# Reworked tail of the MoE stage: last pair's final down projection, scatter, final norm and output stores

A Trainium2 kernel in raw Bass, reviewed for correctness before it was run.

## The reference

~~~python
import math
import jax, jax.numpy as jnp
from jax import lax
import numpy as np
D_MODEL = 1024
BATCH = 1
SEQ = 256
DEPTH = 1
D_RNN = 1024
RNN_BLOCKS = 16
RNN_BLOCK = D_RNN // RNN_BLOCKS
CONV_W = 4
RGLRU_C = 8.0
N_HEADS = 8
HEAD_DIM = 64
V_DIM = 2 * HEAD_DIM
ATT_QK = N_HEADS * 2 * HEAD_DIM
ATT_V = N_HEADS * V_DIM
Q_BLOCK = 128
N_BRANCH = 2
D_IN = 2 * D_RNN + 2 * ATT_QK + ATT_V + N_BRANCH * D_MODEL
NUM_BUCKETS = 32
MAX_EXACT = NUM_BUCKETS // 2
MAX_DISTANCE = 128
N_EXPERTS = 32
TOP_K = 4
D_FF = D_MODEL
SWIGLU_LIMIT = 7.0
SWIGLU_ALPHA = 1.702
MOE_BLOCK = 128
EPS = 1e-6
NEG_INF = -1e30
kernel_name = 'hybrid_rglru_diffattn_moe_block'
def rms_norm(x, g):
    xf = x.astype(jnp.float32)
    y = xf * lax.rsqrt(jnp.mean(xf * xf, axis=-1, keepdims=True) + EPS)
    return (y * g.astype(jnp.float32)).astype(x.dtype)
def lambda_init(layer):
    return 0.8 - 0.6 * math.exp(-0.3 * layer)
def rel_bucket(q_pos, k_pos):
    n = jnp.maximum(q_pos[:, None] - k_pos[None, :], 0)
    nf = jnp.maximum(n, MAX_EXACT).astype(jnp.float32)
    large = MAX_EXACT + (jnp.log(nf / MAX_EXACT) / math.log(MAX_DISTANCE / MAX_EXACT) * (NUM_BUCKETS - MAX_EXACT)).astype(jnp.int32)
    large = jnp.minimum(large, NUM_BUCKETS - 1)
    return jnp.where(n < MAX_EXACT, n, large)
def _lru_combine(c1, c2):
    a1, b1 = c1
    a2, b2 = c2
    return a1 * a2, a2 * b1 + b2
def rglru_branch(xr, gate, conv_w, conv_b, w_a, b_a, w_x, b_x, lru_lambda):
    B, S, _ = xr.shape
    xc = lax.conv_general_dilated(xr, conv_w[:, None, :].astype(xr.dtype), window_strides=(1,), padding=[(CONV_W - 1, 0)], dimension_numbers=('NWC', 'WIO', 'NWC'), feature_group_count=D_RNN) + conv_b
    xb = xc.reshape(B, S, RNN_BLOCKS, RNN_BLOCK)
    r = jax.nn.sigmoid(jnp.einsum('bsnc,ncd->bsnd', xb, w_a) + b_a).reshape(B, S, D_RNN)
    i = jax.nn.sigmoid(jnp.einsum('bsnc,ncd->bsnd', xb, w_x) + b_x).reshape(B, S, D_RNN)
    log_a = -RGLRU_C * r.astype(jnp.float32) * jax.nn.softplus(-lru_lambda.astype(jnp.float32))
    a = jnp.exp(log_a)
    mult = jnp.sqrt(-jnp.expm1(2.0 * log_a))
    u = mult * (i * xc).astype(jnp.float32)
    _, h = lax.associative_scan(_lru_combine, (a, u), axis=1)
    return h.astype(xr.dtype) * jax.nn.gelu(gate, approximate=True)
def diff_attention(q, k, v, lam, lam_init, subln_g, rel_table):
    B, S = q.shape[0], q.shape[1]
    qt = q.transpose(3, 0, 2, 1, 4)
    kt = k.transpose(3, 0, 2, 1, 4)
    vt = v.transpose(0, 2, 1, 3)
    k_pos = jnp.arange(S, dtype=jnp.int32)
    scale = HEAD_DIM ** -0.5
    def block(blk):
        start = blk * Q_BLOCK
        qb = lax.dynamic_slice_in_dim(qt, start, Q_BLOCK, axis=3)
        q_pos = start + jnp.arange(Q_BLOCK, dtype=jnp.int32)
        bias = rel_table[rel_bucket(q_pos, k_pos)].transpose(2, 0, 1).astype(jnp.float32)
        mask = k_pos[None, :] <= q_pos[:, None]
        s = jnp.einsum('nbhqd,nbhkd->nbhqk', qb, kt).astype(jnp.float32) * scale + bias
        p = jax.nn.softmax(jnp.where(mask, s, NEG_INF), axis=-1)
        w = p[0] - lam * p[1]
        return jnp.einsum('bhqk,bhkd->bhqd', w.astype(v.dtype), vt)
    o = lax.map(block, jnp.arange(S // Q_BLOCK, dtype=jnp.int32))
    o = o.transpose(1, 0, 3, 2, 4).reshape(B, S, N_HEADS, V_DIM)
    o = rms_norm(o, subln_g) * (1.0 - lam_init)
    return o.reshape(B, S, ATT_V)
def moe_ffn(h, w_router, b_router, w_gate_e, b_gate_e, w_up_e, b_up_e, w_down_e, b_down_e):
    B, S, D = h.shape
    T = B * S
    TK = T * TOP_K
    xt = h.reshape(T, D)
    logits = (xt @ w_router + b_router).astype(jnp.float32)
    top_val, top_idx = lax.top_k(logits, TOP_K)
    weights = jax.nn.softmax(top_val, axis=-1)
    flat_e = top_idx.reshape(-1)
    flat_tok = jnp.arange(TK, dtype=jnp.int32) // TOP_K
    flat_w = weights.reshape(-1)
    order = jnp.argsort(flat_e)
    s_e, s_tok, s_w = flat_e[order], flat_tok[order], flat_w[order]
    counts = jnp.bincount(flat_e, length=N_EXPERTS)
    starts = jnp.cumsum(counts) - counts
    padded = (counts + MOE_BLOCK - 1) // MOE_BLOCK * MOE_BLOCK
    ends_p = jnp.cumsum(padded)
    starts_p = ends_p - padded
    dest = starts_p[s_e] + (jnp.arange(TK, dtype=jnp.int32) - starts[s_e])
    n_blocks = TK // MOE_BLOCK + N_EXPERTS
    P = n_blocks * MOE_BLOCK
    slot_tok = jnp.full((P,), T, dtype=jnp.int32).at[dest].set(s_tok)
    slot_w = jnp.zeros((P,), jnp.float32).at[dest].set(s_w)
    block_expert = jnp.minimum(jnp.searchsorted(ends_p, jnp.arange(n_blocks, dtype=jnp.int32) * MOE_BLOCK, side='right'), N_EXPERTS - 1)
    x_slots = xt.at[slot_tok].get(mode='fill', fill_value=0).reshape(n_blocks, MOE_BLOCK, D)
    def expert_block(args):
        xb, e = args
        g = xb @ w_gate_e[e] + b_gate_e[e]
        u = xb @ w_up_e[e] + b_up_e[e]
        g = jnp.minimum(g, SWIGLU_LIMIT)
        u = jnp.clip(u, -SWIGLU_LIMIT, SWIGLU_LIMIT)
        act = (u + 1.0) * (g * jax.nn.sigmoid(SWIGLU_ALPHA * g))
        return act @ w_down_e[e] + b_down_e[e]
    y_slots = lax.map(expert_block, (x_slots, block_expert)).reshape(P, D)
    y = jnp.zeros((T, D), h.dtype).at[slot_tok].add(slot_w[:, None].astype(h.dtype) * y_slots, mode='drop')
    return y.reshape(B, S, D)
def setup_inputs(seed: int = 0) -> dict:
    key = jax.random.key(seed)
    ks = jax.random.split(key, 32)
    L = DEPTH
    def nrm(k, shape, scale):
        return jax.random.normal(k, shape, jnp.float32) * scale
    a0 = jax.random.uniform(ks[9], (L, D_RNN), jnp.float32, 0.9, 0.999)
    return {
        'x': nrm(ks[0], (BATCH, SEQ, D_MODEL), 1.0),
        'norm_mix_g': 1.0 + nrm(ks[1], (L, D_MODEL), 0.05),
        'w_in': nrm(ks[2], (L, D_MODEL, D_IN), D_MODEL ** -0.5),
        'conv_w': nrm(ks[3], (L, CONV_W, D_RNN), CONV_W ** -0.5),
        'conv_b': nrm(ks[4], (L, D_RNN), 0.02),
        'w_rg_a': nrm(ks[5], (L, RNN_BLOCKS, RNN_BLOCK, RNN_BLOCK), RNN_BLOCK ** -0.5),
        'b_rg_a': nrm(ks[6], (L, RNN_BLOCKS, RNN_BLOCK), 0.02),
        'w_rg_x': nrm(ks[7], (L, RNN_BLOCKS, RNN_BLOCK, RNN_BLOCK), RNN_BLOCK ** -0.5),
        'b_rg_x': nrm(ks[8], (L, RNN_BLOCKS, RNN_BLOCK), 0.02),
        'lru_lambda': jnp.log(a0) - jnp.log1p(-a0),
        'diff_lambda_q1': nrm(ks[10], (L, HEAD_DIM), 0.1),
        'diff_lambda_k1': nrm(ks[11], (L, HEAD_DIM), 0.1),
        'diff_lambda_q2': nrm(ks[12], (L, HEAD_DIM), 0.1),
        'diff_lambda_k2': nrm(ks[13], (L, HEAD_DIM), 0.1),
        'subln_g': 1.0 + nrm(ks[14], (L, V_DIM), 0.05),
        'rel_bias_table': nrm(ks[15], (NUM_BUCKETS, N_HEADS), 0.3),
        'w_proj_rnn': nrm(ks[16], (L, D_RNN, D_MODEL), D_RNN ** -0.5),
        'w_proj_att': nrm(ks[17], (L, ATT_V, D_MODEL), ATT_V ** -0.5),
        'w_out': nrm(ks[18], (L, D_MODEL, D_MODEL), D_MODEL ** -0.5),
        'norm_ffn_g': 1.0 + nrm(ks[19], (L, D_MODEL), 0.05),
        'w_router': nrm(ks[20], (L, D_MODEL, N_EXPERTS), D_MODEL ** -0.5),
        'b_router': nrm(ks[21], (L, N_EXPERTS), 0.01),
        'w_gate_e': nrm(ks[22], (L, N_EXPERTS, D_MODEL, D_FF), D_MODEL ** -0.5),
        'b_gate_e': nrm(ks[23], (L, N_EXPERTS, D_FF), 0.02),
        'w_up_e': nrm(ks[24], (L, N_EXPERTS, D_MODEL, D_FF), D_MODEL ** -0.5),
        'b_up_e': nrm(ks[25], (L, N_EXPERTS, D_FF), 0.02),
        'w_down_e': nrm(ks[26], (L, N_EXPERTS, D_FF, D_MODEL), D_FF ** -0.5),
        'b_down_e': nrm(ks[27], (L, N_EXPERTS, D_MODEL), 0.02),
        'norm_final_g': 1.0 + nrm(ks[28], (D_MODEL,), 0.05),
    }
def reference(x, norm_mix_g, w_in, conv_w, conv_b, w_rg_a, b_rg_a, w_rg_x, b_rg_x, lru_lambda, diff_lambda_q1, diff_lambda_k1, diff_lambda_q2, diff_lambda_k2, subln_g, rel_bias_table, w_proj_rnn, w_proj_att, w_out, norm_ffn_g, w_router, b_router, w_gate_e, b_gate_e, w_up_e, b_up_e, w_down_e, b_down_e, norm_final_g):
    B, S, D = x.shape
    o0 = 0
    o1 = o0 + D_RNN
    o2 = o1 + D_RNN
    o3 = o2 + ATT_QK
    o4 = o3 + ATT_QK
    o5 = o4 + ATT_V
    for l in range(DEPTH):
        h = rms_norm(x, norm_mix_g[l])
        proj = h @ w_in[l]
        xr, gr = proj[..., o0:o1], proj[..., o1:o2]
        q = proj[..., o2:o3].reshape(B, S, N_HEADS, 2, HEAD_DIM)
        k = proj[..., o3:o4].reshape(B, S, N_HEADS, 2, HEAD_DIM)
        v = proj[..., o4:o5].reshape(B, S, N_HEADS, V_DIM)
        gates = jax.nn.sigmoid(proj[..., o5:].reshape(B, S, N_BRANCH, D_MODEL))
        y_rnn = rglru_branch(xr, gr, conv_w[l], conv_b[l], w_rg_a[l], b_rg_a[l], w_rg_x[l], b_rg_x[l], lru_lambda[l])
        lam_init = lambda_init(l)
        lam = (jnp.exp(jnp.sum(diff_lambda_q1[l].astype(jnp.float32) * diff_lambda_k1[l].astype(jnp.float32)))
               - jnp.exp(jnp.sum(diff_lambda_q2[l].astype(jnp.float32) * diff_lambda_k2[l].astype(jnp.float32))) + lam_init)
        y_att = diff_attention(q, k, v, lam, lam_init, subln_g[l], rel_bias_table)
        merged = gates[..., 0, :] * (y_rnn @ w_proj_rnn[l]) + gates[..., 1, :] * (y_att @ w_proj_att[l])
        x = x + merged @ w_out[l]
        hf = rms_norm(x, norm_ffn_g[l])
        x = x + moe_ffn(hf, w_router[l], b_router[l], w_gate_e[l], b_gate_e[l], w_up_e[l], b_up_e[l], w_down_e[l], b_down_e[l])
    return rms_norm(x, norm_final_g)
_drawn_inputs = setup_inputs
def setup_inputs(seed=0):
    import zlib
    import numpy as np
    out = dict(_drawn_inputs(seed))
    spreads = {}
    factors = {'b_rg_a': 20.541,
     'b_rg_x': 14.037,
     'diff_lambda_q1': 4.374,
     'b_gate_e': 6.717,
     'b_up_e': 8.0,
     'b_down_e': 6.354,
     'b_router': 2.73}
    for name, (base, spread) in spreads.items():
        noise = np.random.default_rng([zlib.crc32(name.encode()), seed]).standard_normal(out[name].shape)
        drawn = base * np.exp(spread * noise) if base else spread * noise
        out[name] = __import__('jax').numpy.asarray(drawn.astype(out[name].dtype))
    for name, factor in factors.items():
        out[name] = (out[name] * factor).astype(out[name].dtype)
    return out
~~~

## The kernel before

This version passed the check below.

Parts that the change does not touch are left out, as marked.

~~~python
import math
from contextlib import ExitStack
import numpy as np
import concourse.bass as bass
from concourse import mybir
F32 = mybir.dt.float32
BF16 = mybir.dt.bfloat16
I32 = mybir.dt.int32
ALU = mybir.AluOpType
ACT = mybir.ActivationFunctionType
AX_X = mybir.AxisListType.X
P = 128
D = 1024
KC = D // P
T = 256
TT = T // P
H = 8
HD = 64
VD = 128
RB = 64
NBUCKET = 32
NE = 32
TOPK = 4
JB = 64
JOBS = 52
MORE = JOBS - NE
BODY = 5
RING = 5
CH = 512
NQ = 2
KQ = KC // NQ
DIFFS = 384
EPS = 1e-6
NEG = -1e30
LIMIT = 7.0
SWIGLU_ALPHA = 1.702
RGLRU_C = 8.0
LAM_INIT = 0.8 - 0.6 * math.exp(-0.3 * 0)
GELU_A = 0.044715
GELU_B = math.sqrt(2.0 / math.pi)
V_CONVW, V_CONVB, V_BA, V_BX, V_LAM, V_SUB, V_FFN = 0, 32, 40, 48, 56, 64, 65
NV = 73
MIX = ["xr", "v", "q", "k", "gr", "g0", "g1"]
COLUMN = {"xr": 0, "gr": D, "q": 2 * D, "k": 3 * D, "v": 4 * D, "g0": 5 * D, "g1": 6 * D}
STREAM = [(m, c) for m in MIX + ["prnn", "patt", "out"] for c in range(D // CH)]
UNITS = ([(m, c, b) for m, c in STREAM if m != "out" for b in range(2)]
# ... lines 47 to 49 left out
def units_through(i):
    return max(u for u, (m, c, _) in enumerate(UNITS) if (m, c) == STREAM[i]) + 1
def bucket_onehot():
    out = np.zeros((NBUCKET + 1, DIFFS), np.float32)
    half = NBUCKET // 2
    for m in range(DIFFS):
        n = T - 1 - m
        if n < 0:
            b = NBUCKET
        elif n < half:
            b = n
        else:
            b = min(half + int(math.log(n / half) / math.log(128 / half) * half), NBUCKET - 1)
        out[b, m] = 1.0
    return out
SIGNALS = """gain_loaded gain_turned gain_ready x_loaded_0 x_loaded_1 vectors_loaded
block_diagonals_cleared block_diagonals_loaded onehot_loaded
rel_loaded lambda_vectors_loaded bias_vector_stored bias_tile_loaded router_loaded ffn_norm_loaded
final_norm_loaded
bias_rows_loaded down_biases_loaded x_again_loaded out_stored
identity_ready constants_ready bias_rows_cleared bias_row_terms triangle_ready job_tiles_cleared
x_squared x_ms x_std x_normed vectors_turned vectors_ready norm_turned norm_low_ready norm_high_ready
bias_vector_done bias_vector_ready lambda_sums_ready lambda_exps_ready softplus_in
softplus_exp softplus_ready conv_ready gates_done gates_out decay_ready multiplier_in
multiplier_ready scan_ready gelu_square gelu_in gelu_tanh rnn_ready
scores_done scores_ready exps_done weights_ready weights_turned weights_out head_done head_out
heads_squared heads_summed heads_ms heads_std att_ready merged mixed
unit_done unit_out projection_out router_scaled
mixed_squared mixed_ms mixed_std ffn_turned ffn_low_out ffn_high_out
logits_done top_ready route_exps mask_ready slots_done slot_columns_ready early_selection counts_done overflow_ready ends_done
weight_ready table_turned table_out jobs_ready late_columns_done job_table_ready
result_gained result_squared result_ms result_std result_inverse fin_low fin_high""".split()
JOB_SIGNALS = """selection gathered_low gathered_high input_low input_high expert_onehot gate_done gate_clamped
sigmoid gate_ready up_done up_clamped activation activation_turned activation_out weighted_selection
scatter_turned scatter_ready half_used down_done output_half_out output_out scattered""".split()
def hybrid_block(nc, A, out):
    with ExitStack() as ctx:
        def sb(name, shape, dt=F32):
            return ctx.enter_context(nc.sbuf_tensor(name, shape, dt))
        def sem(name):
            return ctx.enter_context(nc.semaphore(name))
        WG = sb("w_gate_sb", [P, KC, D])
        WU = sb("w_up_sb", [P, KC, D])
        WD = sb("w_down_sb", [P, KC, D])
        wst = WD[:, :, :].rearrange("p a n -> p (a n)").rearrange("p (s k n) -> p s k n", s=2, k=KC)
        arena = sb("arena", [P, 12, 2048])
        def tile(n, a=KC, off=0, size=2048):
            return arena[:, n, off:off + size].rearrange("p (a b) -> p a b", a=a)
        hT = tile(0)
        hn = tile(1, TT)
        oT = tile(1)
        xrT = tile(2)
        xcT = tile(3)
# ... lines 103 to 174 left out
        edge = [ctx.enter_context(nc.psum_tensor(f"bank{i}", [P, 512], F32)) for i in (0, 1)]
        both = [ctx.enter_context(nc.psum_tensor(f"banks{i}", [P, 2, 512], F32)) for i in (2, 4)]
        last = [ctx.enter_context(nc.psum_tensor(f"bank{i}", [P, 512], F32)) for i in (6, 7)]
# ... lines 178 to 183 left out
        scratch = nc.dram_tensor("bias_scratch", (H, DIFFS), F32, kind="Internal").ap()
# ... lines 185 to 188 left out
        dve_order = sem("dve_order")
        def pair_slot(i, x):
            return (6 * i + x) % RING
        def pair_turn(it, i, x):
            return it * (6 * BODY // RING * 16) + 16 * ((6 * i + x) // RING + 1)
        def broadcast(a, shape):
# ... lines 195 to 197 left out
        def _(eng):
# ... lines 199 to 244 left out
            eng.dma_start(tb[:, :, :], shifted).then_inc(s["bias_tile_loaded"], 16)
            def expert_load(m, slot, q, expert):
                rows = D // NQ
                src = A[m][0][expert, q * rows:(q + 1) * rows, :].rearrange("a (p k) n -> p (a k) n", p=P)
                eng.dma_start(ring[slot][:, q * KQ:(q + 1) * KQ, :], src).then_inc(half_loaded[slot][q], 16)
            for i in range(4, len(STREAM)):
                chunk(i)
                if i == 5:
                    eng.wait_ge(s["bias_rows_cleared"], 1)
                    for copy in range(3):
                        rows = slice(copy * NE, (copy + 1) * NE)
                        eng.dma_start(brow[rows, 0, :], A["b_gate_e"][0]).then_inc(s["bias_rows_loaded"], 16)
                        eng.dma_start(brow[rows, 1, :], A["b_up_e"][0]).then_inc(s["bias_rows_loaded"], 16)
                if i == STREAM.index(("gr", 0)):
                    expert_load("w_gate_e", 0, 0, slice(0, 1))
# ... lines 260 to 270 left out
                if i == STREAM.index(("patt", 1)):
# ... lines 272 to 274 left out
                    eng.wait_ge(s["bias_row_terms"], 5)
                    expert_load("w_up_e", 1, 1, slice(0, 1))
                if i == STREAM.index(("out", 1)):
                    expert_load("w_up_e", 3, 1, slice(1, 2))
            for q in range(NQ):
                eng.wait_ge(s["unit_done"], unit("out", 2 * q + 1) + 1)
                expert_load("w_down_e", 4, q, slice(0, 1))
            def expert_of(n):
                e = eng.value_load(jobi[0:1, n:n + 1] if isinstance(n, int) else jobi[0:1, bass.ds(n, 1)], min_val=0, max_val=NE - 1)
                return bass.ds(e, 1)
            def second_down(it, i, expert):
                for q in range(NQ):
                    eng.wait_ge(job["half_used"], it * (10 * BODY) + (10 * i + q + 1))
                    expert_load("w_down_e", pair_slot(i, 5), q, expert)
            def next_pair(it, i, first, second):
                for x, m, expert in ((6, "w_gate_e", first), (7, "w_up_e", first), (8, "w_gate_e", second),
                                     (9, "w_up_e", second), (10, "w_down_e", first)):
                    for q in range(NQ):
                        if x < 9:
                            eng.wait_ge(job["half_used"], it * (10 * BODY) + (10 * i + 2 * (x - 5) + q + 1))
                        elif q == 0:
                            eng.wait_ge(job["half_used"], it * (10 * BODY) + (10 * i + x))
                        else:
                            eng.wait_ge(job["down_done"], it * (2 * BODY) + (2 * i + x - 8))
                        expert_load(m, pair_slot(i, x), q, expert)
            for i in range(BODY):
                second_down(0, i, slice(2 * i + 1, 2 * i + 2))
                next_pair(0, i, slice(2 * i + 2, 2 * i + 3), slice(2 * i + 3, 2 * i + 4))
            eng.wait_ge(s["job_table_ready"], 1)
            more = eng.value_load(jobi[0:1, JOBS + 1:JOBS + 2], min_val=2, max_val=4)
            with eng.Fori(0, more) as n:
                for i in range(BODY):
                    at = n * (2 * BODY) + (2 * BODY + 2 * i)
                    second_down(n + 1, i, expert_of(at + 1))
                    next_pair(n + 1, i, expert_of(at + 2), expert_of(at + 3))
            second_down(more + 1, 0, expert_of(more * (2 * BODY) + (2 * BODY + 1)))
            eng.wait_ge(job["half_used"], more * (10 * BODY) + (10 * BODY + 3))
            eng.dma_start(gfrow, broadcast(A["norm_final_g"], D)).then_inc(s["final_norm_loaded"], 16)
            for t in range(TT):
                for half, ready in enumerate((s["fin_low"], s["fin_high"])):
                    eng.wait_ge(ready, t + 1)
                    eng.dma_start(out[0, t * P:(t + 1) * P, half * CH:(half + 1) * CH],
                                  result[:, t, half * CH:(half + 1) * CH]).then_inc(s["out_stored"], 16)
            eng.wait_ge(s["out_stored"], 16 * 2 * TT)
        @block.gpsimd
        def _(eng):
            eng.memset(ident[:, :], 0.0).then_inc(s["identity_ready"], 1)
            eng.wait_ge(s["identity_ready"], 1)
            eng.affine_select(out=ident[:, :], in_=ident[:, :], compare_op=ALU.not_equal, fill=1.0, base=0,
                              pattern=[[-1, P]], channel_multiplier=1).then_inc(s["identity_ready"], 1)
            eng.wait_ge(s["identity_ready"], 2)
            eng.memset(rel[NBUCKET:NBUCKET + 1, :], NEG).then_inc(s["constants_ready"], 1)
            eng.wait_ge(s["constants_ready"], 1)
            eng.memset(blkd[:, :, :], 0.0).then_inc(s["block_diagonals_cleared"], 1)
            eng.wait_ge(s["block_diagonals_cleared"], 1)
            eng.memset(ones[:, :], 1.0).then_inc(s["constants_ready"], 1)
            eng.wait_ge(s["constants_ready"], 2)
            eng.iota(iota_slot[:, :].rearrange("p (a b) -> p a b", a=2), [[0, 2], [1, JB]], base=1,
                     channel_multiplier=0, allow_small_or_imprecise_dtypes=True).then_inc(s["constants_ready"], 1)
            eng.wait_ge(s["constants_ready"], 3)
            eng.iota(iota_job[:, :], [[1, JOBS]], base=0, channel_multiplier=0,
                     allow_small_or_imprecise_dtypes=True).then_inc(s["constants_ready"], 1)
            eng.wait_ge(s["constants_ready"], 4)
            eng.iota(ecol[:, :], [[1, 1]], base=0, channel_multiplier=1,
                     allow_small_or_imprecise_dtypes=True).then_inc(s["constants_ready"], 1)
            eng.wait_ge(s["constants_ready"], 5)
            eng.memset(brow, 0.0).then_inc(s["bias_rows_cleared"], 1)
# ... lines 342 to 367 left out
        def _(eng):
# ... lines 369 to 436 left out
            def weights_out(h):
                if h >= 1:
                    eng.wait_ge(s["head_done"], h)
                eng.wait_ge(s["weights_turned"], h + 1)
                eng.activation(wT[:, :], bank[6][:, 0:384], ACT.Copy).then_inc(s["weights_out"], 1)
            def head_out(h):
                eng.wait_ge(s["head_done"], h + 1)
# ... lines 444 to 462 left out
            eng.activation(orr[:, :, :], orr[:, :, :], ACT.Sqrt).then_inc(s["heads_std"], 1)
            def square(part, t, c, n, squared, junk):
                if n > 0:
                    eng.wait_ge(squared, n)
                eng.activation(junk, part, ACT.Square, scale=D ** -0.5,
                               accum_out=small[:, t, c:c + 1]).then_inc(squared, 1)
            def root(t, name):
                eng.wait_ge(s[f"{name}_ms"], t + 1)
                eng.activation(small[:, t, 3:4], small[:, t, 2:3], ACT.Sqrt).then_inc(s[f"{name}_std"], 1)
# ... lines 472 to 476 left out
            for n in range(4):
                c, t = divmod(n, TT)
                eng.wait_ge(s["mixed"], n + 1)
                square(x2[:, t, c * CH:(c + 1) * CH], t, c, n, s["mixed_squared"], junk)
                if c == 0:
                    eng.wait_ge(s["ffn_turned"], t + 1)
                    eng.activation(xT[:, 0:4, t * P:(t + 1) * P], quarters(bank[2 + t]), ACT.Copy
                                   ).then_inc(s["ffn_low_out"], 1)
                else:
                    root(t, "mixed")
            eng.activation(st[:, 0, 0:1], ones[:, 0:1], ACT.Exp)
            for t in range(TT):
                exps_of_logits(t)
            eng.activation(st[:, 0, 1:2], ones[:, 0:1], ACT.Sigmoid)
            eng.wait_ge(s["table_turned"], 1)
            eng.activation(slotT, bank[3][0:NE, 0:T], ACT.Copy)
            eng.activation(gateT, bank[3][0:NE, T:2 * T], ACT.Copy).then_inc(s["table_out"], 1)
            eng.wait_ge(s["job_table_ready"], 1)
            turns = eng.value_load(jobi[0:1, JOBS:JOBS + 1], min_val=3, max_val=5)
            def one_pair(it, i):
                def sigmoid(b):
                    n = it * (2 * BODY) + (2 * i + b + 1)
                    eng.wait_ge(job["gate_clamped"], n)
                    eng.wait_ge(job["gate_ready"], n)
                    eng.activation(sg, gm, ACT.Sigmoid, scale=SWIGLU_ALPHA).then_inc(job["sigmoid"], 1)
                def activation_out(b):
                    eng.wait_ge(job["activation_turned"], it * (2 * BODY) + (2 * i + b + 2))
                    eng.activation(avT[b], quarters(bank[0 if b else 3]), ACT.Copy).then_inc(job["activation_out"], 1)
                def output_out(b):
                    ps = bank[1 if b else 3]
                    eng.wait_ge(job["down_done"], it * (2 * BODY) + (2 * i + b + 1))
                    eng.activation(ys[1 - b][JB:P], ps[JB:P, :], ACT.Copy).then_inc(job["output_half_out"], 1)
                    eng.activation(ys[b][0:JB], ps[0:JB, :], ACT.Copy).then_inc(job["output_out"], 1)
                sigmoid(0)
                activation_out(0)
                sigmoid(1)
                eng.wait_ge(job["scatter_turned"], it * BODY + (i + 2))
                eng.activation(scat, bank[3][:, :].rearrange("p (h t n) -> p h t n", h=2, t=TT), ACT.Copy
                               ).then_inc(job["scatter_ready"], 1)
                activation_out(1)
                output_out(0)
                output_out(1)
            with eng.Fori(0, turns) as it:
                for i in range(BODY):
                    one_pair(it, i)
            one_pair(turns, 0)
            eng.activation(st[:, 0, 2:3], ones[:, 0:1], ACT.Sqrt)
            for t in range(TT):
                for c in range(2):
                    eng.wait_ge(s["result_gained"], 2 * t + c + 1)
                    square(bank[4 + 2 * t + c][:, :], t, c, 2 * t + c, s["result_squared"], sg)
                root(t, "result")
                eng.wait_ge(s["result_gained"], 2 * t + 2)
                eng.wait_ge(s["result_inverse"], t + 1)
                eng.activation(result[:, t, CH:D], result[:, t, CH:D], ACT.Copy, scale=small[:, t, 4:5]
                               ).then_inc(s["fin_high"], 1)
        @block.vector
        def _(eng):
            count = [0]
            def link(ins):
                count[0] += 1
                ins.then_inc(dve_order, 1)
                eng.wait_ge(dve_order, count[0])
            for t in range(TT):
                eng.wait_ge(s["x_squared"], t + 1)
                eng.tensor_scalar(small[:, t, 2:3], small[:, t, 0:1], EPS, None, ALU.add).then_inc(s["x_ms"], 1)
                eng.wait_ge(s["x_std"], t + 1)
                link(eng.reciprocal(small[:, t, 4:5], small[:, t, 3:4]))
                eng.tensor_scalar(hn[:, t, :], hn[:, t, :], small[:, t, 4:5], None, ALU.mult
                                  ).then_inc(s["x_normed"], 1)
                if t == 0:
                    eng.wait_ge(s["gain_turned"], 1)
                    eng.tensor_copy(gainT[:, :], bank[7][:, 0:KC]).then_inc(s["gain_ready"], 1)
            eng.wait_ge(s["gain_ready"], 1)
            for t in range(TT):
# ... lines 552 to 696 left out
            def expert_onehot(n):
                eng.tensor_scalar(ohb, ones[:, 0:JB], ohj[:, n], None, ALU.mult).then_inc(job["expert_onehot"], 1)
            eng.wait_ge(s["merged"], 4)
            expert_onehot(slice(0, 1))
# ... lines 701 to 733 left out
            def slots_in(t):
                eng.wait_ge(s["slots_done"], t + 1)
                eng.wait_ge(s["mask_ready"], t + 1)
                eng.tensor_tensor(jcol[:, t, 0:NE], slot_place[t], r_mask[:, t, :], ALU.mult
                                  ).then_inc(s["slot_columns_ready"], 1)
            def select(t, jobs):
                for b in range(2):
                    ins = eng.tensor_scalar(sel[:, t, b * JB:(b + 1) * JB], iota_slot[:, 0:JB], jcol[:, t, jobs[b]],
                                            small[:, t, 4:5], ALU.is_equal, ALU.mult)
                return ins
            def input_in(q, ps, done):
                scale = g2T[:, q, :].rearrange("p (c a) -> p c a", a=1).to_broadcast([P, KQ, P])
                eng.tensor_tensor(xgT[:, q * KQ:(q + 1) * KQ, :], quarters(ps), scale, ALU.mult).then_inc(done, 1)
            first_jobs = [slice(0, 1), slice(1, 2)]
            eng.wait_ge(s["x_again_loaded"], 16 * TT)
# ... lines 749 to 766 left out
            for q in range(NQ):
                eng.wait_ge(job["gathered_high" if q else "gathered_low"], 1)
                input_in(q, bank[2 + q], job["input_high" if q else "input_low"])
            eng.wait_ge(s["counts_done"], 1)
# ... lines 771 to 811 left out
            turns = eng.value_load(jobi[0:1, JOBS:JOBS + 1], min_val=3, max_val=5)
            def one_pair(it, i, another=True):
                n = it * (2 * BODY) + 2 * i
                def column(m):
# ... lines 816 to 832 left out
                expert_onehot(column(1))
                eng.wait_ge(job["scatter_turned"], it * BODY + (i + 1))
                first = iota_slot[:, :].rearrange("p (a b) -> p a b", a=2)
                for t in range(TT):
                    blocks = selw[:, t, :].rearrange("p (a b) -> p a b", a=3)
                    eng.tensor_scalar(blocks[:, 0:3:2, :], first, jcol[:, t, column(0)], gcol[:, t, column(0)],
                                      ALU.is_equal, ALU.mult)
                    ins = eng.tensor_scalar(blocks[:, 1, :], iota_slot[:, 0:JB], jcol[:, t, column(1)],
                                            gcol[:, t, column(1)], ALU.is_equal, ALU.mult)
                ins.then_inc(job["weighted_selection"], 1)
                if another:
                    eng.wait_ge(job["gathered_high"], it * BODY + (i + 1))
                    for t in range(TT):
                        ins = select(t, [column(2), column(3)])
                    ins.then_inc(job["selection"], 1)
                gate_in(1)
                up_in(1)
                if another:
                    expert_onehot(column(2))
                    for q in range(NQ):
                        eng.wait_ge(job["gathered_high" if q else "gathered_low"], it * BODY + (i + 2))
                        input_in(q, bank[2], job["input_high" if q else "input_low"])
            with eng.Fori(0, turns) as it:
                for i in range(BODY):
                    one_pair(it, i)
            one_pair(turns, 0, False)
            eng.wait_ge(s["final_norm_loaded"], 16)
            for t in range(TT):
                for h in range(2):
                    eng.wait_ge(job["scattered"], turns * (4 * BODY) + (2 * t + h + 1))
                    part = slice(h * CH, (h + 1) * CH)
                    eng.tensor_tensor(result[:, t, part], bank[4 + 2 * t + h][:, :], gfrow[:, part], ALU.mult
                                      ).then_inc(s["result_gained"], 1)
                mean_square(t, "result", 2 * t + 2)
                eng.wait_ge(s["result_std"], t + 1)
                eng.reciprocal(small[:, t, 4:5], small[:, t, 3:4]).then_inc(s["result_inverse"], 1)
                eng.wait_ge(s["result_inverse"], t + 1)
                eng.wait_ge(s["result_gained"], 2 * t + 2)
                eng.tensor_scalar(result[:, t, 0:CH], result[:, t, 0:CH], small[:, t, 4:5], None, ALU.mult
                                  ).then_inc(s["fin_low"], 1)
        @block.tensor
        def _(eng):
            eng.wait_ge(s["identity_ready"], 2)
            eng.wait_ge(s["gain_loaded"], 16)
            eng.transpose(bank[7][:, 0:KC], gain[:, :], ident[0:KC, 0:KC]).then_inc(s["gain_turned"], 1)
            def turn(src, t, ready, turned):
                for half in range(2):
                    eng.wait_ge(ready[half], t + 1)
                    for c in range(4):
                        f = 4 * half + c
                        ins = eng.transpose(bank[2 + 2 * t + half][:, c * P:(c + 1) * P], src[:, t, f * P:(f + 1) * P],
                                            ident[:, :])
                    ins.then_inc(turned, 1)
            for t in range(TT):
                turn(hn, t, [s["x_normed"]] * 2, s["norm_turned"])
            def product(u, rhs=None, lhsT=None, ready=None, between={}):
                m, c, b = UNITS[u]
                i = STREAM.index((m, c))
                if b == 0:
                    eng.wait_ge(chunk_loaded[i % 2], 16 * (i // 2 + 1))
                if u >= 2:
                    if u - 2 < unit("prnn"):
                        eng.wait_ge(s["unit_out"], u - 1)
                    elif u - 2 < unit("out"):
                        eng.wait_ge(s["projection_out"], u - 1 - unit("prnn"))
                    else:
                        eng.wait_ge(s["mixed"], u - 1 - unit("out"))
                w = wst[:, i % 2]
                ps = bank[u % 2]
                if rhs is not None:
                    for n in range(2):
                        for k in range(KC):
                            if ready is not None and n == 0:
                                eng.wait_ge(*ready(k))
                            ins = eng.matmul(ps[:, n * T:(n + 1) * T], w[:, k, (2 * b + n) * P:(2 * b + n + 1) * P],
                                             rhs[:, k, :], start=(k == 0), stop=(k == KC - 1))
                else:
                    for k in range(KC):
                        if k in between:
                            between[k]()
                        if ready is not None:
                            eng.wait_ge(*ready(k))
                        ins = eng.matmul(ps[:, :], lhsT[:, k, b * P:(b + 1) * P], w[:, k, :],
                                         start=(k == 0), stop=(k == KC - 1))
# ... lines 917 to 986 left out
            for n in range(4):
                eng.matmul(bank[2 + n][:, :], ones[:, 0:P], osq[:, 2 * n:2 * n + 2, :].rearrange("p a b -> p (a b)"),
                           start=True, stop=True).then_inc(s["heads_summed"], 1)
            for n in range(1, 4):
                product(unit("prnn", n), rhs=yrT)
# ... lines 992 to 1002 left out
            def logits(t, c):
                eng.wait_ge(s["ffn_high_out" if c else "ffn_low_out"], t + 1)
                for k in range(4 * c, 4 * c + 4):
                    ins = eng.matmul(bank[0][:, t * NE:(t + 1) * NE], xT[:, k, t * P:(t + 1) * P], wr[:, k, :],
# ... lines 1007 to 1009 left out
            def slots(t):
                eng.wait_ge(s["mask_ready"], t + 1)
                place = slot_place[t]
                for earlier in range(t):
                    eng.matmul(place, ones[:, 0:P], r_mask[:, earlier, :], start=(earlier == 0), stop=False)
                eng.matmul(place, tri, r_mask[:, t, :], start=(t == 0), stop=True).then_inc(s["slots_done"], 1)
            def open_sum(t, h):
                eng.matmul(bank[4 + 2 * t + h][:, :], ident[:, :], x2[:, t, h * CH:(h + 1) * CH],
# ... lines 1018 to 1054 left out
            def pair(ps, lhsT, w, swap=0, **flags):
# ... lines 1056 to 1058 left out
                return ins
            def block_of(turned, k):
                return turned[:, k % 4, (k // 4) * JB:(k // 4 + 1) * JB]
            def contraction(it, i, x, b, ps, q):
                w = ring[pair_slot(i, x)]
                eng.wait_ge(half_loaded[pair_slot(i, x)][q], pair_turn(it, i, x))
                for k in range(q * KQ, (q + 1) * KQ):
                    ins = pair(ps, xgT[:, k, b * JB:(b + 1) * JB], w[:, k, :], start=(k == 0), stop=False)
                ins.then_inc(job["half_used"], 1)
            def down(it, i, x, b, ps, q):
                w = ring[pair_slot(i, x)]
                eng.wait_ge(half_loaded[pair_slot(i, x)][q], pair_turn(it, i, x))
                for k in range(q * KQ, (q + 1) * KQ):
                    ins = pair(ps, block_of(avT[b], k), w[:, k, :], swap=b, start=(k == 0), stop=(k == KC - 1))
                ins.then_inc(job["down_done" if q else "half_used"], 1)
            def add_bias(row, ps, done):
                pair(ps, ohb, bpart[:, row, :], start=False, stop=True).then_inc(job[done], 1)
            def turn_activation(ps):
                for c in range(4):
                    ins = eng.transpose(ps[:, c * P:(c + 1) * P], every_fourth(av, c), ident[:, :])
                ins.then_inc(job["activation_turned"], 1)
            def late_columns():
# ... lines 1081 to 1085 left out
                for t in range(TT):
                    o = (TT + t) * MORE
                    eng.matmul(bank[2][:, o:o + MORE], gateT[:, t * P:(t + 1) * P], ohj[0:NE, NE:JOBS],
                               start=True, stop=True)
                eng.matmul(bank[2][0:1, 256:256 + JOBS], ecol[:, :], ohj[0:NE, :], start=True, stop=True
                           ).then_inc(s["late_columns_done"], 1)
            eng.sem_inc(job["activation_turned"], 1)
            eng.sem_inc(job["scatter_turned"], 1)
            eng.wait_ge(job["input_low"], 1)
            contraction(0, 0, 0, 0, bank[0], 0)
            eng.wait_ge(s["overflow_ready"], 1)
            for copy in range(3):
                rows = slice(copy * NE, (copy + 1) * NE)
                eng.matmul(bank[2][rows, 0:1], tri[0:NE, 0:NE], novf, start=True, stop=True)
                eng.matmul(bank[2][rows, 2:3], ident[0:NE, 0:NE], novf, start=True, stop=True)
            eng.matmul(bank[2][0:1, 1:2], ones[0:NE, 0:1], novf, start=True, stop=True).then_inc(s["ends_done"], 1)
            eng.wait_ge(job["input_high"], 1)
            eng.wait_ge(s["slot_columns_ready"], TT)
            eng.wait_ge(s["weight_ready"], TT)
            for t in range(TT):
                eng.transpose(bank[3][0:NE, t * P:(t + 1) * P], jcol[:, t, 0:NE], ident[:, :])
                ins = eng.transpose(bank[3][0:NE, T + t * P:T + (t + 1) * P], r_gate[:, t, :], ident[:, :])
            ins.then_inc(s["table_turned"], 1)
            contraction(0, 0, 0, 0, bank[0], 1)
            eng.wait_ge(s["bias_row_terms"], 5)
            eng.wait_ge(job["expert_onehot"], 1)
            add_bias(0, bank[0], "gate_done")
            eng.wait_ge(s["table_out"], 1)
            eng.wait_ge(s["jobs_ready"], 1)
            late_columns()
            eng.wait_ge(s["down_biases_loaded"], 16)
            for t in range(TT):
                for h in range(2):
                    eng.matmul(bank[4 + 2 * t + h][:, :], gateT[:, t * P:(t + 1) * P], bdrow[:, h * CH:(h + 1) * CH],
                               start=False, stop=True, skip_group_check=True)
            eng.wait_ge(s["job_table_ready"], 1)
            turns = eng.value_load(jobi[0:1, JOBS:JOBS + 1], min_val=3, max_val=5)
            def one_pair(it, i, another=True):
                jobs, pairs = it * (2 * BODY) + 2 * i, it * BODY + i
                contraction(it, i, 1, 0, bank[1], 0)
                contraction(it, i, 1, 0, bank[1], 1)
                add_bias(1, bank[1], "up_done")
                eng.wait_ge(job["gate_clamped"], jobs + 1)
                contraction(it, i, 2, 1, bank[0], 0)
                eng.wait_ge(job["activation"], jobs + 1)
                turn_activation(bank[3])
                contraction(it, i, 2, 1, bank[0], 1)
                eng.wait_ge(job["expert_onehot"], jobs + 2)
                add_bias(0, bank[0], "gate_done")
                contraction(it, i, 3, 1, bank[1], 0)
                eng.wait_ge(job["weighted_selection"], pairs + 1)
                eng.wait_ge(job["activation_out"], jobs + 1)
                for h in range(2):
                    for t in range(TT):
                        ins = eng.transpose(bank[3][:, (2 * h + t) * P:(2 * h + t + 1) * P],
                                            selw[:, t, h * JB:h * JB + P], ident[:, :])
                ins.then_inc(job["scatter_turned"], 1)
                contraction(it, i, 3, 1, bank[1], 1)
                add_bias(1, bank[1], "up_done")
                eng.wait_ge(job["scatter_ready"], pairs + 1)
                down(it, i, 4, 0, bank[3], 0)
                eng.wait_ge(job["activation"], jobs + 2)
                turn_activation(bank[0])
                if another:
                    eng.wait_ge(job["selection"], pairs + 2)
                    for t in range(TT):
                        ins = gather(0, bank[2], t)
                    ins.then_inc(job["gathered_low"], 1)
                down(it, i, 4, 0, bank[3], 1)
                eng.wait_ge(job["activation_out"], jobs + 2)
                for q in range(NQ):
                    down(it, i, 5, 1, bank[1], q)
                if another:
                    eng.wait_ge(job["input_low"], pairs + 2)
                    for t in range(TT):
                        ins = gather(1, bank[2], t)
                    ins.then_inc(job["gathered_high"], 1)
                eng.wait_ge(job["output_half_out"], jobs + 2)
                for t in range(TT):
                    for h in range(2):
                        if (t, h) == (0, 1):
                            eng.wait_ge(job["output_out"], jobs + 2)
                        eng.matmul(bank[4 + 2 * t + h][:, :], scat[:, h, t, :], ys[h], start=False,
                                   stop=True, skip_group_check=True).then_inc(job["scattered"], 1)
                if another:
                    for q in range(NQ):
                        eng.wait_ge(job["input_high" if q else "input_low"], pairs + 2)
                        contraction(it, i, 6, 0, bank[0], q)
                    eng.wait_ge(job["expert_onehot"], jobs + 3)
                    add_bias(0, bank[0], "gate_done")
            with eng.Fori(0, turns) as it:
                for i in range(BODY):
                    one_pair(it, i)
            one_pair(turns, 0, False)
_INS = ["x", "norm_mix_g", "w_in", "conv_w", "conv_b", "w_rg_a", "b_rg_a", "w_rg_x", "b_rg_x", "lru_lambda",
        "diff_lambda_q1", "diff_lambda_k1", "diff_lambda_q2", "diff_lambda_k2", "subln_g", "rel_bias_table",
        "w_proj_rnn", "w_proj_att", "w_out", "norm_ffn_g", "w_router", "b_router", "w_gate_e", "b_gate_e",
        "w_up_e", "b_up_e", "w_down_e", "b_down_e", "norm_final_g"]
def kernel(**inputs):
    from concourse import bacc
    from concourse.bass_utils import run_bass_kernel_spmd
    nc = bacc.Bacc("TRN2", target_bir_lowering=False, num_devices=1)
    arrays, args = {}, {}
    for name in _INS:
        a = np.ascontiguousarray(inputs[name])
        arrays[f"in_{name}"] = a
        args[name] = nc.dram_tensor(f"in_{name}", a.shape, mybir.dt.from_np(a.dtype), kind="ExternalInput").ap()
    arrays["in_bucket_onehot"] = bucket_onehot()
    args["bucket_onehot"] = nc.dram_tensor("in_bucket_onehot", (NBUCKET + 1, DIFFS), F32, kind="ExternalInput").ap()
    result = nc.dram_tensor("out_0", (1, T, D), F32, kind="ExternalOutput").ap()
# ... lines 1196 to 1199 left out
~~~

## The change

The change shortens the tail after the last expert pair. The last job's second half of down weights arrives as two smaller DMAs so that the matmuls can start on the first part, and the first job of the pair is scattered while those weights are still coming. The last output is evacuated by ScalarE and VectorE in parallel from two PSUM banks. The final norm squares the accumulators straight from PSUM before the gain is applied, and ScalarE issues the stores of the upper output halves itself.

~~~diff
--- before.py
+++ after.py
@@ -80,9 +80,9 @@
 weight_ready table_turned table_out jobs_ready late_columns_done job_table_ready
 result_gained result_squared result_ms result_std result_inverse fin_low fin_high""".split()
 JOB_SIGNALS = """selection gathered_low gathered_high input_low input_high expert_onehot gate_done gate_clamped
 sigmoid gate_ready up_done up_clamped activation activation_turned activation_out weighted_selection
-scatter_turned scatter_ready half_used down_done output_half_out output_out scattered""".split()
+scatter_turned scatter_ready half_used down_done output_half_out output_out last_high_out scattered""".split()
 def hybrid_block(nc, A, out):
     with ExitStack() as ctx:
         def sb(name, shape, dt=F32):
             return ctx.enter_context(nc.sbuf_tensor(name, shape, dt))
@@ -306,16 +306,22 @@
                 for i in range(BODY):
                     at = n * (2 * BODY) + (2 * BODY + 2 * i)
                     second_down(n + 1, i, expert_of(at + 1))
                     next_pair(n + 1, i, expert_of(at + 2), expert_of(at + 3))
-            second_down(more + 1, 0, expert_of(more * (2 * BODY) + (2 * BODY + 1)))
+            last = expert_of(more * (2 * BODY) + (2 * BODY + 1))
+            eng.wait_ge(job["half_used"], more * (10 * BODY) + (10 * BODY + 1))
+            expert_load("w_down_e", pair_slot(0, 5), 0, last)
+            eng.wait_ge(job["half_used"], more * (10 * BODY) + (10 * BODY + 2))
+            rows = A["w_down_e"][0][last, D // NQ:D, :].rearrange("a (p k) n -> p (a k) n", p=P)
+            for part in range(2):
+                two = slice(2 * part, 2 * part + 2)
+                eng.dma_start(ring[pair_slot(0, 5)][:, KQ + 2 * part:KQ + 2 * part + 2, :], rows[:, two, :]
+                              ).then_inc(half_loaded[pair_slot(0, 5)][1], 16)
             eng.wait_ge(job["half_used"], more * (10 * BODY) + (10 * BODY + 3))
             eng.dma_start(gfrow, broadcast(A["norm_final_g"], D)).then_inc(s["final_norm_loaded"], 16)
             for t in range(TT):
-                for half, ready in enumerate((s["fin_low"], s["fin_high"])):
-                    eng.wait_ge(ready, t + 1)
-                    eng.dma_start(out[0, t * P:(t + 1) * P, half * CH:(half + 1) * CH],
-                                  result[:, t, half * CH:(half + 1) * CH]).then_inc(s["out_stored"], 16)
+                eng.wait_ge(s["fin_low"], t + 1)
+                eng.dma_start(out[0, t * P:(t + 1) * P, 0:CH], result[:, t, 0:CH]).then_inc(s["out_stored"], 16)
             eng.wait_ge(s["out_stored"], 16 * 2 * TT)
         @block.gpsimd
         def _(eng):
             eng.memset(ident[:, :], 0.0).then_inc(s["identity_ready"], 1)
@@ -492,9 +498,9 @@
             eng.activation(slotT, bank[3][0:NE, 0:T], ACT.Copy)
             eng.activation(gateT, bank[3][0:NE, T:2 * T], ACT.Copy).then_inc(s["table_out"], 1)
             eng.wait_ge(s["job_table_ready"], 1)
             turns = eng.value_load(jobi[0:1, JOBS:JOBS + 1], min_val=3, max_val=5)
-            def one_pair(it, i):
+            def one_pair(it, i, another=True):
                 def sigmoid(b):
                     n = it * (2 * BODY) + (2 * i + b + 1)
                     eng.wait_ge(job["gate_clamped"], n)
                     eng.wait_ge(job["gate_ready"], n)
@@ -514,23 +520,35 @@
                 eng.activation(scat, bank[3][:, :].rearrange("p (h t n) -> p h t n", h=2, t=TT), ACT.Copy
                                ).then_inc(job["scatter_ready"], 1)
                 activation_out(1)
                 output_out(0)
-                output_out(1)
+                if another:
+                    output_out(1)
+                else:
+                    eng.wait_ge(job["down_done"], it * (2 * BODY) + (2 * i + 2))
+                    eng.activation(ys[0][JB:P], bank[1][JB:P, :], ACT.Copy).then_inc(job["output_out"], 1)
             with eng.Fori(0, turns) as it:
                 for i in range(BODY):
                     one_pair(it, i)
-            one_pair(turns, 0)
+            one_pair(turns, 0, False)
             eng.activation(st[:, 0, 2:3], ones[:, 0:1], ACT.Sqrt)
-            for t in range(TT):
+            def squares(t):
                 for c in range(2):
-                    eng.wait_ge(s["result_gained"], 2 * t + c + 1)
+                    eng.wait_ge(job["scattered"], turns * (4 * BODY) + (2 * t + c + 5))
                     square(bank[4 + 2 * t + c][:, :], t, c, 2 * t + c, s["result_squared"], sg)
-                root(t, "result")
+            def high(t):
                 eng.wait_ge(s["result_gained"], 2 * t + 2)
                 eng.wait_ge(s["result_inverse"], t + 1)
                 eng.activation(result[:, t, CH:D], result[:, t, CH:D], ACT.Copy, scale=small[:, t, 4:5]
                                ).then_inc(s["fin_high"], 1)
+                eng.wait_ge(s["fin_high"], t + 1)
+                eng.dma_start(out[0, t * P:(t + 1) * P, CH:D], result[:, t, CH:D]).then_inc(s["out_stored"], 16)
+            squares(0)
+            root(0, "result")
+            squares(1)
+            high(0)
+            root(1, "result")
+            high(1)
         @block.vector
         def _(eng):
             count = [0]
             def link(ins):
@@ -855,16 +873,20 @@
             with eng.Fori(0, turns) as it:
                 for i in range(BODY):
                     one_pair(it, i)
             one_pair(turns, 0, False)
+            eng.wait_ge(job["down_done"], turns * (2 * BODY) + 2)
+            eng.tensor_copy(ys[1][0:JB], bank[0][0:JB, :]).then_inc(job["last_high_out"], 1)
             eng.wait_ge(s["final_norm_loaded"], 16)
+            def gained(t, h):
+                eng.wait_ge(s["result_squared"], 2 * t + h + 1)
+                part = slice(h * CH, (h + 1) * CH)
+                eng.tensor_tensor(result[:, t, part], bank[4 + 2 * t + h][:, :], gfrow[:, part], ALU.mult
+                                  ).then_inc(s["result_gained"], 1)
             for t in range(TT):
-                for h in range(2):
-                    eng.wait_ge(job["scattered"], turns * (4 * BODY) + (2 * t + h + 1))
-                    part = slice(h * CH, (h + 1) * CH)
-                    eng.tensor_tensor(result[:, t, part], bank[4 + 2 * t + h][:, :], gfrow[:, part], ALU.mult
-                                      ).then_inc(s["result_gained"], 1)
+                gained(t, 0)
                 mean_square(t, "result", 2 * t + 2)
+                gained(t, 1)
                 eng.wait_ge(s["result_std"], t + 1)
                 eng.reciprocal(small[:, t, 4:5], small[:, t, 3:4]).then_inc(s["result_inverse"], 1)
                 eng.wait_ge(s["result_inverse"], t + 1)
                 eng.wait_ge(s["result_gained"], 2 * t + 2)
@@ -1119,8 +1141,23 @@
                     eng.matmul(bank[4 + 2 * t + h][:, :], gateT[:, t * P:(t + 1) * P], bdrow[:, h * CH:(h + 1) * CH],
                                start=False, stop=True, skip_group_check=True)
             eng.wait_ge(s["job_table_ready"], 1)
             turns = eng.value_load(jobi[0:1, JOBS:JOBS + 1], min_val=3, max_val=5)
+            def last_down(first, end):
+                w = ring[pair_slot(0, 5)]
+                place = [bank[1][JB:P, :], bank[0][0:JB, :]]
+                for k in range(first, end):
+                    for h in range(2):
+                        ins = eng.matmul(place[h], block_of(avT[1], k), w[:, k, h * CH:(h + 1) * CH], start=(k == 0),
+                                         stop=(k == KC - 1))
+                if end == KC:
+                    ins.then_inc(job["down_done"], 1)
+            def scatter_job(b):
+                for t in range(TT):
+                    for h in range(2):
+                        rows = slice((b ^ h) * JB, ((b ^ h) + 1) * JB)
+                        eng.matmul(bank[4 + 2 * t + h][:, :], scat[rows, h, t, :], ys[h][rows], start=False,
+                                   stop=True, skip_group_check=True).then_inc(job["scattered"], 1)
             def one_pair(it, i, another=True):
                 jobs, pairs = it * (2 * BODY) + 2 * i, it * BODY + i
                 contraction(it, i, 1, 0, bank[1], 0)
                 contraction(it, i, 1, 0, bank[1], 1)
@@ -1152,10 +1189,24 @@
                         ins = gather(0, bank[2], t)
                     ins.then_inc(job["gathered_low"], 1)
                 down(it, i, 4, 0, bank[3], 1)
                 eng.wait_ge(job["activation_out"], jobs + 2)
-                for q in range(NQ):
-                    down(it, i, 5, 1, bank[1], q)
+                if another:
+                    for q in range(NQ):
+                        down(it, i, 5, 1, bank[1], q)
+                else:
+                    eng.wait_ge(half_loaded[pair_slot(i, 5)][0], pair_turn(it, i, 5))
+                    last_down(0, KQ)
+                    eng.wait_ge(job["output_out"], jobs + 1)
+                    scatter_job(0)
+                    eng.wait_ge(half_loaded[pair_slot(i, 5)][1], pair_turn(it, i, 5))
+                    last_down(KQ, KQ + 2)
+                    eng.wait_ge(half_loaded[pair_slot(i, 5)][1], pair_turn(it, i, 5) + 16)
+                    last_down(KQ + 2, KC)
+                    eng.wait_ge(job["output_out"], jobs + 2)
+                    eng.wait_ge(job["last_high_out"], 1)
+                    scatter_job(1)
+                    return
                 if another:
                     eng.wait_ge(job["input_low"], pairs + 2)
                     for t in range(TT):
                         ins = gather(1, bank[2], t)
~~~

## The check

The check is the build for the chip, then a run in the instruction-level simulator with its race detector on. The run must end, and the outputs must be finite and agree with the reference within bounds. The ways it can end:

A. it passes
B. a data race: two accesses to the same memory (SBUF, PSUM or DRAM) that nothing orders, a PSUM bank conflict among them
C. a semaphore race: a wait that different increments can meet, or an increment or clear that is not ordered with a wait and can change what the wait sees
D. deadlock or hang: instructions wait on each other for ever, whether the build finds the cycle, the simulator stops, or the run times out
E. NaN or inf turns up in an output or on the way
F. wrong values: finite, but they differ from the reference by more than the check allows
G. a read of memory that was never written or still holds another tile's data, or an access out of bounds
H. the build refuses the kernel: no space, an operand or instruction that the hardware rules do not allow, or a check of the builder such as low-precision accumulation
I. the chip stops the program with an error

## The review, before the run

**Split weight load (least trusted).** Sync issues two DMAs back to back, both with `.then_inc(half_loaded[pair_slot(0, 5)][1], 16)`. No wait separates them.

TensorE waits for `pair_turn(it, i, 5)`, runs `last_down(KQ, KQ + 2)`, then waits for `+ 16`. `pair_slot(0, 5)` is 0 and `pair_turn` is 96·it + 32. With turns = 3 the semaphore stands at 304 after the x = 0 load, and the waits are for 320 and 336.

While both DMAs are in flight, up to 32 unit increments can arrive above 304. The wait for 320 needs any 16 of them, for example 10 from the first part and 6 from the second. The Trainium skill, "DMA: Bandwidth & Descriptors", says each DMA's engines post their increments independently. It adds that two DMAs in flight on one semaphore can satisfy the earlier wait before the earlier data has landed. Issuing both from one queue does not order their completion.

So the wait for 320 does not identify the DMA that filled k = 4, 5. The wait for 336 is sound, because it needs every increment.

The visible older code avoids this pattern. It has `x_loaded_0` and `x_loaded_1`, and `half_loaded[slot][q]` per half. `out_stored` is waited on only at its total, and so is `x_again_loaded` in the wait shown. Nothing after the first wait closes the gap.

**Reuse of slot 0.** The first-half load waits for `half_used` at (more+1)·50 + 1 and the second for + 2. These are the two halves of x = 0, with more = turns − 1. Safe. `last_down` omits the x = 5 `half_used` increment, but no visible wait needs it; sync's last wait is for + 3.

**`down_done`.** x = 4 gives turns·10 + 1 and `last_down` with `end == KC` gives + 2. ScalarE and VectorE wait for + 2. Safe.

**PSUM banks 0 and 1.** Bank 0 held the turned activation. TensorE waits for `activation_out` at jobs + 2 before overwriting it. Bank 1 was read for the up product, covered by `activation` at jobs + 2. ScalarE then reads bank 1 and VectorE bank 0, so there is no bank conflict. Each accumulation region starts once at k = 0 and shares its bank with no other open group.

**Scatter layout.** `rows = (b ^ h) * JB` gives job 0 rows 0:64 of `ys[0]` and rows 64:128 of `ys[1]`, and job 1 the rest. This matches `output_out` and the block order first, second, first in `selw`. `output_out` at jobs + 1 also covers the earlier ScalarE copy, which is in order on the same engine. Different row tiles go to different banks within each `scatter_job`.

**`ys` handoff.** VectorE writes `ys[1][0:JB]` after `down_done`; TensorE waits for `last_high_out`. ScalarE writes `ys[0][JB:P]`; TensorE waits for `output_out` at jobs + 2. Safe.

**`scattered`.** The last pair now gives 8 increments. The final write of bank 4 + 2t + c is number 2t + c + 5, which is what `squares` waits for.

**Final norm.** VectorE reads each bank only after `result_squared` 2t + h + 1, so it follows ScalarE's read. `sg` as junk is safe because VectorE's last read precedes `activation`, on which TensorE waited before scattering. `squares(1)` and `high(0)` come before `root(1)`, and VectorE reaches `mean_square(1)` without `high(0)`, so there is no cycle.

**Stores.** Two from Sync and two from ScalarE total 64, equal to `16 * 2 * TT`. ScalarE waits for its own `fin_high` before issuing.

**Shapes and numerics.** `rows[:, two, :]` is [128, 2, 1024], matching the ring slice. The arithmetic is only reordered.

Chances: A 15%, B 7%, C 70%, D 2%, E 1%, F 1%, G 1%, H 2%, I 1%.

Forecast: C

## The result

The version failed with a semaphore race.

~~~text
SemaphoreRace: PE (I-4515) waits for semaphore $228 ring_0_loaded_1 >= 320, which can be met by SP (I-885) (incremented it to 320) and also by SP (I-890) (incremented it to 336): on hardware the wait may pass after either.
~~~

## The repair

A later version passed the same check. Against the failing version:

~~~diff
--- before.py
+++ after.py
@@ -60,19 +60,19 @@
             b = n
         else:
             b = min(half + int(math.log(n / half) / math.log(128 / half) * half), NBUCKET - 1)
         out[b, m] = 1.0
     return out
 SIGNALS = """gain_loaded gain_turned gain_ready x_loaded_0 x_loaded_1 vectors_loaded
 block_diagonals_cleared block_diagonals_loaded onehot_loaded
 rel_loaded lambda_vectors_loaded bias_vector_stored bias_tile_loaded router_loaded ffn_norm_loaded
 final_norm_loaded
-bias_rows_loaded down_biases_loaded x_again_loaded out_stored
+bias_rows_loaded down_biases_loaded x_again_loaded last_part_loaded out_stored
 identity_ready constants_ready bias_rows_cleared bias_row_terms triangle_ready job_tiles_cleared
 x_squared x_ms x_std x_normed vectors_turned vectors_ready norm_turned norm_low_ready norm_high_ready
 bias_vector_done bias_vector_ready lambda_sums_ready lambda_exps_ready softplus_in
 softplus_exp softplus_ready conv_ready gates_done gates_out decay_ready multiplier_in
 multiplier_ready scan_ready gelu_square gelu_in gelu_tanh rnn_ready
 scores_done scores_ready exps_done weights_ready weights_turned weights_out head_done head_out
 heads_squared heads_summed heads_ms heads_std att_ready merged mixed
 unit_done unit_out projection_out router_scaled
 mixed_squared mixed_ms mixed_std ffn_turned ffn_low_out ffn_high_out
@@ -309,19 +309,19 @@
                     next_pair(n + 1, i, expert_of(at + 2), expert_of(at + 3))
             last = expert_of(more * (2 * BODY) + (2 * BODY + 1))
             eng.wait_ge(job["half_used"], more * (10 * BODY) + (10 * BODY + 1))
             expert_load("w_down_e", pair_slot(0, 5), 0, last)
             eng.wait_ge(job["half_used"], more * (10 * BODY) + (10 * BODY + 2))
             rows = A["w_down_e"][0][last, D // NQ:D, :].rearrange("a (p k) n -> p (a k) n", p=P)
             for part in range(2):
                 two = slice(2 * part, 2 * part + 2)
                 eng.dma_start(ring[pair_slot(0, 5)][:, KQ + 2 * part:KQ + 2 * part + 2, :], rows[:, two, :]
-                              ).then_inc(half_loaded[pair_slot(0, 5)][1], 16)
+                              ).then_inc(s["last_part_loaded"] if part else half_loaded[pair_slot(0, 5)][1], 16)
             eng.wait_ge(job["half_used"], more * (10 * BODY) + (10 * BODY + 3))
             eng.dma_start(gfrow, broadcast(A["norm_final_g"], D)).then_inc(s["final_norm_loaded"], 16)
             for t in range(TT):
                 eng.wait_ge(s["fin_low"], t + 1)
                 eng.dma_start(out[0, t * P:(t + 1) * P, 0:CH], result[:, t, 0:CH]).then_inc(s["out_stored"], 16)
             eng.wait_ge(s["out_stored"], 16 * 2 * TT)
         @block.gpsimd
         def _(eng):
             eng.memset(ident[:, :], 0.0).then_inc(s["identity_ready"], 1)
@@ -1194,19 +1194,19 @@
                     for q in range(NQ):
                         down(it, i, 5, 1, bank[1], q)
                 else:
                     eng.wait_ge(half_loaded[pair_slot(i, 5)][0], pair_turn(it, i, 5))
                     last_down(0, KQ)
                     eng.wait_ge(job["output_out"], jobs + 1)
                     scatter_job(0)
                     eng.wait_ge(half_loaded[pair_slot(i, 5)][1], pair_turn(it, i, 5))
                     last_down(KQ, KQ + 2)
-                    eng.wait_ge(half_loaded[pair_slot(i, 5)][1], pair_turn(it, i, 5) + 16)
+                    eng.wait_ge(s["last_part_loaded"], 16)
                     last_down(KQ + 2, KC)
                     eng.wait_ge(job["output_out"], jobs + 2)
                     eng.wait_ge(job["last_high_out"], 1)
                     scatter_job(1)
                     return
                 if another:
                     eng.wait_ge(job["input_low"], pairs + 2)
                     for t in range(TT):
                         ins = gather(1, bank[2], t)
~~~

## Which parts matter

Each of these was run through the same check:

- only the part of the repair at lines 69 to 69 (from `bias_rows_loaded down_biases_loaded x_again_loaded out_stored`) of the failing version: failed with a semaphore race, as before
- the repair without its part at lines 318 to 318 (from `).then_inc(half_loaded[pair_slot(0, 5)][1], 16)`) of the failing version: failed with a semaphore race, as before
- the repair without its part at lines 1203 to 1203 (from `eng.wait_ge(half_loaded[pair_slot(i, 5)][1], pair_turn(it, i, 5) + 16)`) of the failing version: deadlocked ("DeadlockException: Deadlock detected! / simulate(): machine quiescent with 25 timeline(s) still parked — deadlock: /   core 0 I-1366: parked on SemWait { wait: SyncWait { sync_type: semaphore, id: 221, ant_name: Some("job_down_done"), wait_mode: sem_ge_reg, wait_value: None, wait_reg: Some("Activation_tmp_1345") }, receive_overhead_ns: 8 }")

## Why

**The fault.** In the Sync block the last pair's second half of down weights is loaded by two DMAs. The loop `for part in range(2)` issues both with `.then_inc(half_loaded[pair_slot(0, 5)][1], 16)`, and no wait stands between them. TensorE gives the two increments separate meanings. It waits for `pair_turn(it, i, 5)` before `last_down(KQ, KQ + 2)`, then for `pair_turn(it, i, 5) + 16` before `last_down(KQ + 2, KC)`.

**The arithmetic.** `pair_slot(0, 5)` is 5 % 5 = 0, so the semaphore is the `ring_0_loaded_1` of the message. `pair_turn(it, 0, 5)` is 96·it + 16·(5 // 5 + 1) = 96·it + 32. The message's 320 gives it = 3, which is `one_pair(turns, 0, False)` with turns = 3.

The slot's x = 0 load brings the semaphore to 96·3 + 16 = 304. That load has landed by then: before issuing either part, Sync waits for `half_used` at `more * (10 * BODY) + (10 * BODY + 2)`. TensorE reaches that count only after its own wait for 304.

From 304, the first part brings the count to 320 (I-885) and the second to 336 (I-890). Both DMAs may be in flight together, so `>= 320` can be met with increments of either. That is what the tool says: the wait "may pass after either". The second wait needs all 32 increments and does not have this ambiguity. It comes too late for k = 4 and 5, whose matmuls are already issued.

**The repair.** Three lines act together:

- The name `last_part_loaded` is added to `SIGNALS`.
- The DMA line becomes `s["last_part_loaded"] if part else half_loaded[pair_slot(0, 5)][1]`.
- The second wait becomes `eng.wait_ge(s["last_part_loaded"], 16)`.

After this, only the first part can raise `ring_0_loaded_1` from 304 to 320, and only the second part raises the new semaphore. Each wait names one DMA. This is a cure, because the matmuls on k = 4 and 5 now follow the landing of exactly their own bytes.

**What the runs of parts show.** Adding the name alone leaves the race. Adding the name and changing the wait, with the DMA line left as it was, also leaves it: the second part still counts on the old semaphore while the wait for 320 stands. So moving the increment is what removes the race.

Moving the increment without changing the wait deadlocks. In code order, TensorE stops at `pair_turn(it, i, 5) + 16` = 336, on a semaphore that now ends at 320. `last_down(KQ + 2, KC)`, which carries the last `down_done` increment, comes after that wait. ScalarE's `eng.wait_ge(job["down_done"], it * (2 * BODY) + (2 * i + 2))` therefore never passes. That agrees with the parked wait printed on `job_down_done`. The print shows one of 25 parked timelines, so identifying it with this line is a reading of the code.

Dropping only the `SIGNALS` line from the repair was not run.

**What has nothing to do with it.** The repair leaves the rest of the change as it was and passes: the two-bank evacuation, the split scatter, the squares taken from PSUM and the stores issued by ScalarE.

**Not settled.** The failing run stopped on the checker's report. It does not show whether the simulated weights or the output were wrong.

## On a chip

Yes, it could do harm: TensorE could multiply k = 4 and 5 while some partitions of that quarter still hold the slot's earlier gate weights, which gives finite wrong values with no error. This rests on the Trainium skill page "DMA: Bandwidth & Descriptors", which says that up to 16 engines post their increments independently and reports stale partitions on trn2 when two DMAs in flight shared one semaphore. This kernel was not run on a chip.

## The review in hindsight

The forecast and the named place were both right. The deciding step was to set the two DMAs against the two waits with numbers: "With turns = 3 the semaphore stands at 304 after the x = 0 load, and the waits are for 320 and 336." The tool printed 320 and 336 on the same semaphore.

The review then asked what could meet the lower wait while both DMAs were in flight: "The wait for 320 needs any 16 of them". It did not accept issue order on one queue as order of completion. It also separated the unsafe wait from the sound one, since 336 needs every increment, and the message names only the wait for 320.

The other suspicions it closed, such as `down_done`, banks 0 and 1, `scattered` and the stores, are in code that the repair left alone and that passed.

## What to carry to other kernels

When one DMA is split into pieces so that work can start on the first, give each piece its own semaphore, or let the consumer wait only for the total. A wait for a partial count on a semaphore shared by two DMAs in flight does not say which one has landed, even if one queue issues both. When an increment moves to another semaphore, move the wait with it: here moving only the increment deadlocked, and moving only the wait left the race.
